# A change to a kernel

A Trainium2 kernel in Tile. Each change is traced through the code before it is run; then its result is given, and at the end why.

## The inputs

From the reference program:

~~~python
D_MODEL = 1024
BATCH = 1
SEQ = 1024
DEPTH = 1
HEAD_DIM = 64
FOX_HEADS = 8
NSA_HEADS = 8
NSA_KV_GROUPS = 2
NSA_REP = NSA_HEADS // NSA_KV_GROUPS
CMP_BLOCK = 32
CMP_STRIDE = 16
CMP_HIDDEN = 256
SLC_BLOCK = 64
SLC_TOPK = 16
WINDOW = 512
Q_BLOCK = 128
REL_BUCKETS = 32
REL_MAX_DIST = 128
D_FF = 4 * D_MODEL
RMS_EPS = 1e-6
NEG_INF = -1e30
FORCED_SCORE = 1e4
SCALE = HEAD_DIM ** -0.5
FOX_W = FOX_HEADS * HEAD_DIM
NSA_W = NSA_HEADS * HEAD_DIM
KV_W = NSA_KV_GROUPS * HEAD_DIM
IN_SPLITS = (FOX_W, FOX_W, FOX_W, FOX_HEADS,
             NSA_W, KV_W, KV_W, KV_W, KV_W, KV_W, KV_W, 3 * NSA_HEADS,
             D_MODEL, D_MODEL)
IN_WIDTH = sum(IN_SPLITS)
kernel_name = "hybrid_fox_nsa_gated_block"
_drawn_inputs = setup_inputs
def setup_inputs(seed: int = 0) -> dict:
    key = jax.random.key(seed)
    ks = jax.random.split(key, 20)
    def w(k, shape, fan_in):
        return jax.random.normal(k, shape, jnp.float32) * fan_in ** -0.5
    def gain(k, shape):
        return 1.0 + 0.05 * jax.random.normal(k, shape, jnp.float32)
    nrm = lambda k, shape: jax.random.normal(k, shape, jnp.float32)
    L = DEPTH
    return {
        "x": nrm(ks[0], (BATCH, SEQ, D_MODEL)),
        "rel_bias_table": 0.5 * nrm(ks[1], (REL_BUCKETS, NSA_HEADS)),
        "g_attn": gain(ks[2], (L, D_MODEL)),
        "w_in": w(ks[3], (L, D_MODEL, IN_WIDTH), D_MODEL),
        "b_forget": 3.0 + 0.5 * nrm(ks[4], (L, FOX_HEADS)),
        "cmp_pe_k": 0.5 * nrm(ks[5], (L, CMP_BLOCK, HEAD_DIM)),
        "cmp_w1_k": w(ks[6], (L, CMP_BLOCK * HEAD_DIM, CMP_HIDDEN), CMP_BLOCK * HEAD_DIM),
        "cmp_w2_k": w(ks[7], (L, CMP_HIDDEN, HEAD_DIM), CMP_HIDDEN),
        "cmp_pe_v": 0.5 * nrm(ks[8], (L, CMP_BLOCK, HEAD_DIM)),
        "cmp_w1_v": w(ks[9], (L, CMP_BLOCK * HEAD_DIM, CMP_HIDDEN), CMP_BLOCK * HEAD_DIM),
        "cmp_w2_v": w(ks[10], (L, CMP_HIDDEN, HEAD_DIM), CMP_HIDDEN),
        "w_br_fox": w(ks[11], (L, FOX_W, D_MODEL), FOX_W),
        "w_br_nsa": w(ks[12], (L, NSA_W, D_MODEL), NSA_W),
        "w_out": w(ks[13], (L, D_MODEL, D_MODEL), D_MODEL),
        "g_mlp": gain(ks[14], (L, D_MODEL)),
        "w_ff1": w(ks[15], (L, D_MODEL, D_FF), D_MODEL),
        "w_ff2": w(ks[16], (L, D_FF, D_MODEL), D_FF),
        "g_final": gain(ks[17], (D_MODEL,)),
    }
def setup_inputs(seed=0):
    import zlib
    import numpy as np
    out = dict(_drawn_inputs(seed))
    spreads = {}
    factors = {'g_attn': 3.498, 'cmp_pe_k': 7.772}
    for name, (base, spread) in spreads.items():
        noise = np.random.default_rng([zlib.crc32(name.encode()), seed]).standard_normal(out[name].shape)
        drawn = base * np.exp(spread * noise) if base else spread * noise
        out[name] = __import__('jax').numpy.asarray(drawn.astype(out[name].dtype))
    for name, factor in factors.items():
        out[name] = (out[name] * factor).astype(out[name].dtype)
    return out
~~~

## The kernel

This version passes the check below. Parts that the changes do not touch are left out, as marked.

~~~python
import math
from contextlib import ExitStack, nullcontext
import numpy as np
import concourse.bass as bass
import concourse.tile as tile
from concourse import mybir
from concourse.masks import make_identity
F32 = mybir.dt.float32
FR = mybir.dt.float32r
BF = mybir.dt.bfloat16
AF = mybir.ActivationFunctionType
OP = mybir.AluOpType
PSUM = bass.MemoryType.PSUM
DRAM = bass.MemoryType.DRAM
P = 128
T = 1024
D = 1024
NT = 8
H = 512
HD = 64
NH = 8
# ... lines 22 to 24 left out
CPAD = 64
# ... lines 26 to 47 left out
def ap(t, off, dims):
    return bass.AP(tensor=t.tensor, offset=t.offset + off, ap=dims)
class Steps:
    def __init__(self):
        self.steps, self.late, self.ws = [], [], []
    def add(self, cost, fn, w=None):
        if w is not None:
            self.ws.append((len(self.steps), w))
        self.steps.append((cost, fn))
        if cost:
            for e in self.late:
                e[0] -= cost
            while self.late and self.late[0][0] <= 0:
                _, c, f, w = self.late.pop(0)
                self.add(c, f, w)
    def after(self, wait, cost, fn, w=None):
        if self.late:
            wait = max(wait, self.late[-1][0])
        self.late.append([wait, cost, fn, w])
# ... lines 67 to 75 left out
    out, i, j, ca, cb = [], 0, 0, 0, 0
# ... lines 77 to 87 left out
    for _, f in steps:
        f()
MM = 216.0
TR = 108.0
class Kernel:
# ... lines 93 to 96 left out
    def pools(self):
        tc, ctx = self.tc, self.ctx
        self.cp = ctx.enter_context(tc.tile_pool(name="const", bufs=1))
        self.small = ctx.enter_context(tc.tile_pool(name="small", bufs=2))
        self.dp = ctx.enter_context(tc.tile_pool(name="dram", bufs=1, space=DRAM))
        self.ps = ctx.enter_context(tc.tile_pool(name="ps", bufs=1, space=PSUM))
        self.wp = ctx.enter_context(tc.tile_pool(name="wp", bufs=2))
        self.big = ctx.enter_context(tc.tile_pool(name="big", bufs=4))
        self.accs = self.ps.tile([P, H], F32, tag="A", bufs=1, name="accs")
        self.an = 0
    def psS(self, name):
        return self.ps.tile([P, H], F32, tag="S", bufs=3, name=name)
    def psT(self, name):
        return self.ps.tile([P, H], F32, tag="T", bufs=2, name=name)
    def psA(self, name):
        self.an ^= 1
        return self.accs[:, self.an * 256:self.an * 256 + 256]
    def psP(self, name):
        return self.ps.tile([P, H], F32, tag="Pj", bufs=2, name=name)
    def mm(self, *a, **k):
        self.last = self.nc.tensor.matmul(*a, **k)
    def tr(self, *a, **k):
        self.last = self.nc.tensor.transpose(*a, **k)
    def wadd(self, parts, name, shape=(8, P), pool=None, gates=False, now=False):
        self.wq.append((parts, name, shape, pool, gates))
        if now:
            self.place(len(self.wq) - 1)
        return len(self.wq) - 1
# ... lines 125 to 130 left out
        for _, w in sorted(st.ws):
# ... lines 132 to 160 left out
    RAW, SPL = 2, 3
    early = {}
    wcap = 3
    VT, VTN = 2, 3
    def wget(self, w):
        n = self.wpos[w]
        self.wload(n + 1)
        self.wsplit(n)
        self.wload(n + self.RAW)
        self.wsplit(n + 1)
        self.wload(n + 1 + self.RAW)
        return self.wdone[n]
# ... lines 173 to 194 left out
        rows = tmp.tile([32, P], F32, tag="ot", bufs=3, name="rows")
        nc.sync.dma_start(rows[0:16], a["cmp_pe_k"].rearrange("l (t s) d -> (l t) (s d)", s=2))
        nc.sync.dma_start(rows[16:32], a["cmp_pe_v"].rearrange("l (t s) d -> (l t) (s d)", s=2))
        pt = self.psA("rowsT")
# ... lines 199 to 223 left out
        return self.big.tile([P, 8, H], dtype, tag="big", name=name)
# ... lines 225 to 229 left out
    def turn_tile(self, y, half, j, name, psf=None):
        nc = self.nc
        hi, lo = self.hT[half]
# ... lines 233 to 241 left out
    def proj(self, st, n, half, name, done, psf=None, parts=1):
        nc = self.nc
        box = {}
# ... lines 245 to 261 left out
    def proj_half(self, st, n, half, name, done, psf=None):
# ... lines 263 to 269 left out
        one = self.small.tile([P, 1], F32, tag="ss", name="warm")
# ... lines 271 to 283 left out
        for _ in range(self.WARM):
# ... lines 285 to 287 left out
        gb = fp.tile([P, T], F32, tag="cb", bufs=1, name="g_attn_b")
# ... lines 289 to 291 left out
        self.wgate = self.wp.tile([P, 8, P], FR, tag="wh", bufs=self.SPL, name="wh_g")
# ... lines 293 to 327 left out
        q0, q1 = split(qs[0], self.AT0), split(qs[1], self.AT1_)
# ... lines 329 to 343 left out
        box = {}
# ... lines 345 to 366 left out
                self.gate = cp.tile([P, NT, 24], F32, name="gate")
# ... lines 368 to 402 left out
            on = self.att.tile([8, T], F32, tag="cb", bufs=1, name="on")
# ... lines 404 to 416 left out
        first = lambda: self.tc.high_priority(offset=self.PRIO)
# ... lines 418 to 425 left out
        for half in range(2):
# ... lines 427 to 435 left out
        pt = self.psA("rel")
# ... lines 437 to 441 left out
        self.farb = self.cp.tile([P, NH], F32, name="farb")
# ... lines 443 to 453 left out
        self.w_d = self.dp.tile([8, 32, 768], F32, name="w_d")
# ... lines 455 to 462 left out
        self.y_d = self.dp.tile([8, 16, 128], F32, name="y_d")
        nc.sync.dma_start(self.y_d, y)
    def q_pair(self, st, c0, name, out, bufs, psf=None):
        nc = self.nc
        n = self.wadd([(None, self.wcols(c0))], name)
        def done(half, ps):
            if half == 0:
                out["q"] = [self.att.tile([P, T], FR, tag="Q", bufs=bufs, name=f"Q{name}_{j}") for j in range(2)]
            c = slice(half * H, half * H + H)
            for j, q in enumerate(out["q"]):
                own = slice(64 * j, 64 * j + 64)
                oth = slice(64 - 64 * j, 128 - 64 * j)
                nc.scalar.activation(q[own, c], ps[own], AF.Copy, scale=-SCALE)
                nc.vector.scalar_tensor_tensor(q[oth, c], ps[own], -SCALE, q[own, c].bitcast(F32),
                                               OP.mult, OP.subtract)
        for half in range(2):
            self.proj_half(st, n, half, name, lambda ps, half=half: done(half, ps), psf)
    def k_pair(self, st, parts, name, alloc, late=None):
        nc = self.nc
        n = self.wadd(parts, name)
        box = {}
        def done(half, ps):
            if half == 0:
                box["k"] = alloc()
            c = slice(half * H, half * H + H)
            for j, (kk, ll) in enumerate(box["k"]):
                own = slice(64 * j, 64 * j + 64)
                oth = slice(64 - 64 * j, 128 - 64 * j)
                nc.scalar.copy(kk[own, c], ps[own])
                nc.scalar.copy(kk[oth, c], ps[own])
                nc.vector.tensor_sub(ll[own, c], ps[own], kk[own, c].bitcast(F32))
                nc.gpsimd.tensor_scalar(ll[oth, c], ll[own, c].bitcast(F32), 1.0, 1.0, op0=OP.mult, op1=OP.mult)
        for half in range(2):
# ... lines 496 to 502 left out
    def v_pair(self, st, parts, name, out, bufs, psf=None, pool=None):
        nc = self.nc
        n = self.wadd(parts, name, pool=pool)
        box = {}
        def done(half, ps):
            if half == 0:
                out["v"] = self.att.tile([P, NT, 2, P], FR, tag="V", bufs=bufs, name=f"V{name}")
            vt = self.att.tile([P, H], F32, tag="vt", bufs=self.VT, name=f"vt{name}{half}")
            nc.scalar.copy(vt, ps)
            box[half] = vt
# ... lines 513 to 521 left out
        for half in range(2):
# ... lines 523 to 527 left out
    def compress(self, st, c0, w1, w2, pecol, name, last):
        nc = self.nc
        n = self.wadd([(None, self.wcols(c0))], name)
        ns = [self.wadd([(None, w1[r * 512:r * 512 + 512, :].rearrange("(t p) j -> p t j", p=P))],
                        f"w1{name}{r}", shape=(4, 256)) for r in range(4)]
        box = {}
        def done(half, ps):
            if half == 0:
                box["eb"] = self.att.tile([P, 2, T], F32, tag="K", bufs=4, name=f"e_{name}")
                box["e"] = box["eb"][:, 0].rearrange("p (g m) -> p g m", g=2)
            pv = ps.rearrange("p (m s) -> p m s", s=2)
            for g in range(2):
                for s in range(2):
                    nc.scalar.copy(box["e"][64 * s:64 * s + 64, g, half * 256:half * 256 + 256],
                                   pv[64 * g:64 * g + 64, :, s])
# ... lines 543 to 585 left out
        for half in range(2):
            self.proj_half(st, n, half, name, lambda ps, half=half: done(half, ps))
        s1 = st[-1]
        s1.after(0, 0, lambda: blocks(0))
        for r in range(4):
            s1.after(s1.wait() + self.CW[0], 12 * 110, lambda r=r: mats(r), ns[r])
        s1.after(s1.wait() + self.CW[1], 2 * TR, turn)
        s1.after(s1.wait() + self.CW[1], 8 * 60, lambda: last(*box["hw"]))
# ... lines 594 to 596 left out
        self.vcmp = cp.tile([P, 2, P], FR, name="vcmp")
# ... lines 598 to 628 left out
        def done(half, ps):
            s = self.att.tile([P, H], F32, tag="vt", bufs=self.VT, name=f"sg{c0}_{f}{half}")
            nc.scalar.activation(s, ps, AF.Tanh, scale=0.5)
            nc.gpsimd.tensor_scalar(s, s, 0.5, 0.5, op0=OP.mult, op1=OP.add)
            nc.sync.dma_start(dst[f * P:(f + 1) * P, half * H:(half + 1) * H], s)
        for half in range(2):
# ... lines 635 to 644 left out
    def scores(self, steps, qf, kf, i, off, spans, name, done, diag=False):
# ... lines 646 to 672 left out
    def softmax(self, p, nm, name, gate=None):
        nc, sp = self.nc, self.small
        den = sp.tile([P, 1], F32, tag="den", bufs=8, name=f"den{name}")
        nc.scalar.activation(p, p, AF.Exp, bias=nm, scale=-1.0, accum_out=den)
        r = sp.tile([P, 1], F32, tag="rd", bufs=8, name=f"rd{name}")
        nc.vector.reciprocal(r, den)
        nc.gpsimd.tensor_scalar(p, p, r, 1.0 if gate is None else gate, op0=OP.mult, op1=OP.mult)
    def turn(self, blocks, dst, name, fold=None):
        nc = self.nc
        pt = self.psT(f"pt{name}")
# ... lines 683 to 685 left out
        th, tl = dst
        if fold is not None:
            up, dn = th[0:HD, fold], th[HD:P, fold]
# ... lines 689 to 693 left out
            src, th, tl = pt[:, rest], th[:, rest], tl[:, rest]
        else:
            src = pt[:, 0:n]
        if len(th.shape) == 3:
# ... lines 698 to 716 stand in the diff
    def row_tile(self, g, name):
# ... lines 718 to 724 stand in the diff
        state = {"first": True}
        def turn(c):
            blocks, alloc, uses, *fold = chunks[c]
            tiles = alloc()
            b = blocks()
            self.turn(b, tiles[0], f"{acc_name}_{c}", *fold)
# ... lines 731 to 745 stand in the diff
        for c in range(nch + 2):
            if c < nch:
                steps.append((4 * TR, lambda c=c: turn(c)))
            if c >= 2:
                steps.append((4 * 109, lambda c=c: mats(c - 2)))
        return steps
    def fox_unit(self, h, g, qf, kf, vf):
        nc = self.nc
        j = h % 2
        rows, s1 = {}, []
        def load_bias():
            if g == self.gorder[0]:
                self.cb = self.att.tile([P, T], F32, tag="cb", bufs=1, name=f"cb{h}")
# ... lines 759 to 761 left out
        for x, i in enumerate((2 * g, 2 * g + 1)):
            n = P * (i + 1)
            nm = f"f{h}_{i}"
            def dst(x=x, nm=nm):
# ... lines 766 to 772 left out
        chunks = []
        a = 2 * g
        def pt():
            th, tl = self.pt_tile(f"f{h}_{g}")
            return (th, tl), th, tl
        def dg():
            dh, dl = self.diag[self.dn % len(self.diag)]
            self.dn += 1
            return (dh[:, P:H], dl[:, P:H]), dh, dl
        for t in range(0, a, 2):
            chunks.append((lambda t=t: [blk(0, t), blk(1, t), blk(0, t + 1), blk(1, t + 1)], pt,
                           lambda b, t=t: [(v(t), b[1][:, 0:256], b[2][:, 0:256], 256),
                                           (v(t + 1), b[1][:, 256:512], b[2][:, 256:512], 256)]))
        chunks.append((lambda: [blk(1, a + 1), blk(0, a), blk(1, a)], dg,
# ... lines 787 to 793 stand in the diff
        for d in range(n):
            t = pool.tile([P, 2, H], FR, tag=f"diag{d}", bufs=1, name=f"diag{len(zs)}{d}")
            for z in zs:
                for x in range(2):
# ... lines 798 to 908 stand in the diff
                        [(start[min(u, len(units))], 1, cum[k]) for k, u in holds])
        def rate():
            done, lo, hi = cum[self.fed], 0.0, 1e9
            for t, kind, c in bounds:
                slope = (c - done) / max(t - self.att_ns, 500.0)
                if kind == 0 and c > done:
                    if slope > hi:
                        return hi
                    lo = max(lo, slope)
                elif kind == 1 and c >= done and t > self.att_ns:
                    if slope < lo:
                        return lo
                    hi = min(hi, slope)
            return lo
        def free():
            return self.fed < min([len(feed)] + [k for k, u in holds if self.unit < u])
        trail = []
# ... lines 926 to 931 stand in the diff
                with self.tc.issue_after(trail[0][1]):
                    feed[self.fed - 1][1]()
# ... lines 934 to 942 stand in the diff
                self.owed += c * rate()
                while free() and self.owed >= 0.5 * (cum[self.fed + 1] - cum[self.fed]):
                    one()
        prev, mark = [], 0.0
        for self.unit, (s1, s2, k) in enumerate(units + [([], [], len(feed))]):
            while self.fed < k:
# ... lines 949 to 951 left out
            while prev and free() and self.att_ns + cum[self.fed] - mark < (self.LAT if self.unit > 1 else self.LAT1):
                one()
            both = interleave(s1, prev, self.LEAD)
            at = max([i for i, x in enumerate(both) if any(x is y for y in s1)], default=-1) + 1
            emit(both[:at])
            mark = self.att_ns + cum[self.fed]
# ... lines 958 to 963 stand in the diff
    def attention(self):
        nc, tc, a = self.nc, self.tc, self.a
        self.of_d = self.dp.tile([512, T], F32, name="of_d")
        self.on_d = self.dp.tile([512, T], F32, name="on_d")
        self.ga_d = self.dp.tile([D, T], F32, name="ga_d")
        self.gb_d = self.dp.tile([D, T], F32, name="gb_d")
        def fox_qkv(st, p):
# ... lines 971 to 975 left out
            psf = self.psS if len(st) == 4 else None
# ... lines 977 to 984 left out
        pairs = [fox_qkv(qs4, 0)]
        for st in qs4:
            self.commit(st)
        gl = [(O_GA, f, self.ga_d) for f in range(8)] + [(O_GB, f, self.gb_d) for f in range(8)]
        dl, holds = [0], []
# ... lines 990 to 997 left out
        f0, f2, kvs, qs = Steps(), Steps(), [{}, {}], []
        two = lambda g, c0, c1: [(slice(0, HD), self.wcols(c0 + g * HD, HD)),
                                 (slice(HD, P), self.wcols(c1 + g * HD, HD))]
        def nsa_k(st, g, late=None):
            out = kvs[g]
            def alloc():
                kst = self.att.tile([P, 2, CPAD + T], FR, tag="KS", bufs=1, name=f"ks{g}")
# ... lines 1005 to 1014 left out
        def nsa_q(st, p):
            out = {}
            self.q_pair((st,), O_NQ + p * P, f"nq{p}", out, 4, None if p else self.psS)
            qs.append(out)
        nsa_k(f0, 0)
        nsa_q(f0, 0)
        nsa_v(f0, 0)
# ... lines 1022 to 1044 stand in the diff
        while gl:
            self.branch_gate((fa, fb), *gl.pop(0))
        f2.flush()
        base = len(f2.steps)
        f2.ws += [(base + i, w) for i, w in fa.ws]
        f2.steps += fa.steps
        f2.add(0, self.load_of)
# ... lines 1052 to 1066 stand in the diff
            self.att = fp
            self.phase_a([st.steps for st in qs4])
            self.make_diag(fp, 1, (0,))
            with tc.issue_after(self.turned[1]), tc.issue_after(self.last.ins):
# ... lines 1071 to 1079 left out
            units = []
            for h in range(NH):
                o, j = pairs[h // 2], h % 2
                for g in self.gorder:
                    units.append((*self.fox_unit(h, g, lambda o=o, j=j: o["q"][j], lambda o=o, j=j: o["k"][j],
                                                 lambda o=o: o["v"]), dl[h // 2]))
# ... lines 1086 to 1104 stand in the diff
                tail += f2.steps[k][0]
            self.attend(units, f2.steps[:k], holds2, {self.ON3: lambda: self.load_on((3,))})
            run(f2.steps[k:])
    NGATE = 6
    DM = 8000.0
# ... lines 1110 to 1156 stand in the diff
            nc.vector.tensor_mul(sg, ps, sg)
            nc.sync.dma_start(self.ga_d[f * P:(f + 1) * P, half * H:(half + 1) * H], sg)
        box = {}
        def stage(f, half):
            if f < self.FST:
                sg = self.att.tile([P, H], F32, tag="vt", bufs=self.VT, name=f"msf{f}{half}")
            else:
                if not box:
                    box["t"] = self.att.tile([P, 4, H], F32, tag="V", bufs=2, name="msf")
                sg = box["t"][:, 2 * (f % 2) + half]
            nc.sync.dma_start(sg, self.ga_d[f * P:(f + 1) * P, half * H:(half + 1) * H])
            return sg
        self.branch(st, self.a["w_br_fox"], stage, "f", lambda: self.of, done)
    def load_of(self):
        self.of = [self.big_tile(f"of{half}") for half in range(2)]
        self.load_o(self.of, self.of_d, range(4), "of")
    def merge(self):
# ... lines 1174 to 1178 left out
        xp = self.o4 = self.ctx.enter_context(tc.tile_pool(name="o4", bufs=8))
        box = {}
        mrg = [None, None]
        st = Steps()
        def done(f, half, ps, sg):
            sg, pf = sg
            nc.vector.tensor_mul(sg, ps, sg)
            nc.vector.tensor_add(sg, sg, pf)
            if mrg[half] is None:
                mrg[half] = (hx_tile(f"mh{half}") if half else self.big_tile("mh0"), hx_tile(f"ml{half}"))
            th, tl = (t[:, f] for t in mrg[half])
            nc.scalar.copy(th, sg)
            nc.vector.tensor_sub(tl, sg, th.bitcast(F32))
        def stage(f, half):
            if f < 2:
                if not box:
                    box["t"] = self.big_tile("msn", F32)
                c = 4 * f + 2 * half
                t = box["t"][:, c:c + 2]
            else:
                t = xp.tile([P, 2, H], F32, tag="o", name=f"msn{f}{half}")
            for x, d in enumerate((self.gb_d, self.ga_d)):
                nc.sync.dma_start(t[:, x], d[f * P:(f + 1) * P, half * H:(half + 1) * H])
            return t[:, 0], t[:, 1]
# ... lines 1203 to 1205 left out
        for r, blocks in enumerate(self.WO):
# ... lines 1207 to 1240 left out
            def part(n, i):
                u, ch = blocks[n]
                mine = [x for x in range(8) if blocks[x][1] == ch]
                first, last = n == mine[0], n == mine[-1]
                if first:
                    wide = (i < 2, ch == 1, ch == 0)[r]
                    acc[ch, i] = (self.psS if wide else self.psP)(f"wo{r}{ch}{i}")
                th, j = divmod(i, 4)
                wpart(acc[ch, i], mrg[th], wo[r, u, ch], 2 * u, slice(j * P, j * P + P), first, last)
                if last:
                    x1_done(i, ch, acc[ch, i])
# ... lines 1252 to 1265 left out
        def dest(key, j, alloc, whole=False):
# ... lines 1267 to 1325 left out
        done, self.defer = self.defer, None
# ... lines 1327 to 1332 left out
    WO = ([(u, ch) for ch in range(2) for u in range(4)],
# ... lines 1334 to 1339 left out
    LEADU = 4
# ... lines 1341 to 1370 left out
        hi = self.wp.tile([P, n, P], FR, tag="wh", bufs=self.SPL, name=f"w1h{u}{g}")
        lo = self.wp.tile([P, n, P], FR, tag="wl", bufs=self.SPL, name=f"w1l{u}{g}")
# ... lines 1373 to 1379 left out
            p, q = (self.wp.tile([P, 8, P], F32, tag="wr", bufs=self.RAW, name=f"ss{x}_{u}") for x in range(2))
# ... lines 1381 to 1424 left out
        def act(c, src=None):
            nc.scalar.activation(c, c if src is None else src, AF.Relu)
            nc.scalar.activation(c, c, AF.Square)
        def add(n, bank):
            self.added = nc.vector.tensor_add(U[n], U[bank], U[n]).ins
            act(U[n])
# ... lines 1431 to 1447 left out
            add_to("s1", nc.vector.tensor_add, "h21", "h22")
            add_to("s2", nc.vector.tensor_sub, "s1", "h11")
# ... lines 1450 to 1455 left out
        order = [(u, i) for u in range(self.LEADU) for i in range(2, 7)]
# ... lines 1457 to 1471 left out
    G = 4
# ... lines 1473 to 1477 left out
        W, ops, banks, box = {}, {}, {}, {"n": 0}
# ... lines 1479 to 1531 left out
        one = [self.psS, self.psS, self.psS, self.psX]
        two = [self.psT, self.psT, self.psP, self.psP]
# ... lines 1534 to 1595 left out
            x = self.wp.tile([P, D], F32, tag=tag, bufs=self.RAW if tag == "wr" else self.SPL, name=f"x2_{i}")
# ... lines 1597 to 1639 left out
def host_arrays(inputs):
    arrays = {}
    for name in _INS:
        a = np.ascontiguousarray(inputs[name])
        if name in _ONE_LAYER:
            a = a.reshape(a.shape[1:])
        arrays[name] = a
    arrays["onehot"] = bucket_onehot()
    return arrays
# ... lines 1649 to 1655 stand in the diff
        aps[name] = nc.dram_tensor(f"in_{name}_dram", a.shape, mybir.dt.from_np(a.dtype),
                                   kind="ExternalInput").ap()
    out = nc.dram_tensor("out_0_dram", (T, D), F32, kind="ExternalOutput").ap()
    with tile.TileContext(nc, schedule_with_timeline_sim=True) as tc:
# ... lines 1660 to 1662 left out
~~~

## The check

Each version is built for the chip and then run in the instruction-level simulator with its race detector on. The run must end, and the outputs must be finite and agree with the reference within bounds. A version can fail by a data race, a semaphore race, a deadlock, NaN or inf, wrong values, a read of memory that it has not written, or a refusal by the build. The simulator fills memory that was never written with NaN and refuses most reads of bytes that still belong to an earlier tile. Tile gives a tile its slot at its first write; tiles of one tag take their slots in the order in which the code first writes them, while other ready work may be reordered; a deadlock over slots is found when the kernel is built.

## Change 1, to the kernel above

~~~diff
--- before.py
+++ after.py
@@ -698,19 +698,22 @@
             src = src.rearrange("p (a b) -> p a b", b=th.shape[2])
         nc.scalar.copy(th, src)
         nc.vector.tensor_sub(tl, src, th.bitcast(F32))
-    def finish(self, pa, dst, j, q0, name):
-        nc = self.nc
-        own = slice(64 * j, 64 * j + 64)
-        oth = slice(64 - 64 * j, 128 - 64 * j)
+    def finish(self, pa, js, dst, q0, name):
+        nc = self.nc
         t = self.att.tile([P, 256], F32, tag="ot", bufs=3, name=f"ot{name}")
-        nc.scalar.copy(t[own], pa[oth])
-        nc.vector.tensor_add(t[own], pa[own], t[own])
+        for n, j in enumerate(js):
+            own = slice(64 * j, 64 * j + 64)
+            oth = slice(64 - 64 * j, 128 - 64 * j)
+            c = slice(256 * n, 256 * n + 256)
+            nc.scalar.copy(t[own], pa[oth, c])
+            nc.vector.tensor_add(t[own], pa[own, c], t[own])
+        rows = slice(64 * js[0], 64 * js[-1] + 64)
         if dst is not None:
-            nc.sync.dma_start(dst[:, q0:q0 + 256], t[own])
+            nc.sync.dma_start(dst[:, q0:q0 + 256], t[rows])
             return
         on, c = self.on[q0 // H], slice(q0 % H, q0 % H + 256)
-        nc.scalar.copy(on[own, 3, c], t[own])
-        nc.vector.tensor_sub(on[own, 7, c], t[own], on[own, 3, c].bitcast(F32))
+        nc.scalar.copy(on[rows, 3, c], t[rows])
+        nc.vector.tensor_sub(on[rows, 7, c], t[rows], on[rows, 3, c].bitcast(F32))
     def pt_tile(self, name):
         t = self.att.tile([P, 2, H], FR, tag="PT", bufs=3, name=f"PT{name}")
         return t[:, 0], t[:, 1]
@@ -718,7 +721,7 @@
         if g < 2:
             return self.att.tile([P, H], F32, tag="P0", bufs=2, name=name)
         return self.att.tile([P, T], F32, tag="P1", bufs=2, name=name)
-    def pv(self, chunks, acc_name, done):
+    def pv(self, chunks, acc_name, done, whole=False):
         nc = self.nc
         box = {}
         nch = len(chunks)
@@ -731,15 +734,16 @@
             box[c] = tiles
         def mats(c):
             if state["first"]:
-                box["acc"] = self.psA("acc" + acc_name)
+                box["acc"] = self.accs if whole else self.psA("acc" + acc_name)
             us = chunks[c][2](box[c])
             acc = box["acc"]
             for x, (w, th, tl, n) in enumerate(us):
                 end = c == nch - 1 and x == len(us) - 1
+                o = n(acc) if callable(n) else acc[:, 0:n]
                 if tl is not None:
-                    self.mm(acc[:, 0:n], w, tl, start=state["first"], stop=False)
+                    self.mm(o, w, tl, start=state["first"], stop=False)
                     state["first"] = False
-                self.mm(acc[:, 0:n], w, th, start=False, stop=end)
+                self.mm(o, w, th, start=False, stop=end)
             if c == nch - 1:
                 done(acc)
         steps = []
@@ -787,7 +791,7 @@
                        lambda b: [(v(a + 1), b[1][:, 0:256], b[2][:, 0:256], 256),
                                   (v(a), b[1][:, 256:512], b[2][:, 256:512], 256)]))
         dst = self.of_d[h * HD:(h + 1) * HD, :]
-        s2 = self.pv(chunks, f"f{h}_{g}", lambda acc: self.finish(acc, dst, j, g * 256, f"f{h}_{g}"))
+        s2 = self.pv(chunks, f"f{h}_{g}", lambda acc: self.finish(acc, (j,), dst, g * 256, f"f{h}_{g}"))
         return s1, s2
     def make_diag(self, pool, n, zs):
         self.diag, self.dn = [], 0
@@ -798,111 +802,108 @@
                     self.nc.gpsimd.tensor_scalar(t[:, x, z * P:(z + 1) * P], self.zero, 1.0, 1.0,
                                                  op0=OP.mult, op1=OP.mult)
             self.diag.append((t[:, 0], t[:, 1]))
-    def nsa_unit(self, h, g, qf, ksf, kwf, vf):
-        nc = self.nc
-        j, g_ = h % 2, h // 4
+    def nsa_unit(self, p, g, qf, ksf, kwf, vf):
+        nc = self.nc
+        g_ = p // 2
         rows, s1 = {}, []
+        a, b = 2 * g, 2 * g + 1
         def load_bias():
-            if g == self.order(h)[0]:
-                self.ww = self.att.tile([P, 640], F32, tag="ww", bufs=2, name=f"ww{h}")
-                for x in range(4):
-                    nc.sync.dma_start(self.ww[32 * x:32 * x + 32],
-                                      ap(self.w_d, h * 32 * 768 + 127 - 32 * x, [[767, 32], [1, 640]]))
-            rows["ww"] = self.ww
+            if g == self.order(p)[0]:
+                self.wc = self.att.tile([P, 2, 120], F32, tag="wcmp", bufs=2, name=f"wcmp{p}")
+                for x in range(8):
+                    nc.sync.dma_start(self.wc[16 * x:16 * x + 16],
+                                      ap(self.y_d, p * 4096 + 7 - x, [[128, 16], [2048, 2], [1, 120]]))
+                self.ww = []
+                for j in range(2):
+                    w = self.att.tile([P, 640], F32, tag="ww", bufs=3, name=f"ww{2 * p + j}")
+                    for x in range(4):
+                        nc.sync.dma_start(w[32 * x:32 * x + 32],
+                                          ap(self.w_d, (2 * p + j) * 32 * 768 + 127 - 32 * x, [[767, 32], [1, 640]]))
+                    self.ww.append(w)
+            rows["ww"], rows["wc"] = self.ww, self.wc
+        def row(kind, j, x, w, tag, nm):
+            if (kind, j, x) not in rows:
+                rows[kind, j, x] = self.att.tile([P, w], F32, tag=tag, bufs=2, name=nm)
+            return rows[kind, j, x]
         s1.append((0, load_bias))
-        a, b = 2 * g, 2 * g + 1
-        for x, i in enumerate((a, b)):
-            n = P * (i + 1)
-            nm = f"n{h}_{i}"
-            gt = lambda br, i=i: self.gate[:, i, 3 * h + br:3 * h + br + 1]
-            t0 = max(0, i - 4)
-            nw = P * (i + 1 - t0)
-            def dp(x=x, nm=nm):
-                if ("p", x) not in rows:
-                    rows["p", x] = self.row_tile(g, "p" + nm)
-                return rows["p", x]
-            def dw(x=x, nm=nm):
-                if ("w", x) not in rows:
-                    rows["w", x] = (self.att.tile([P, CPAD + 512], F32, tag="W0", bufs=2, name="w" + nm) if g < 2
-                                    else self.att.tile([P, CPAD + 640], F32, tag="W1", bufs=2, name="w" + nm))
-                return rows["w", x]
-            near = max(0, n - 2 * P)
-            spans = [(0, CPAD, "c", lambda i=i: self.wcmp[:, h, 56 - 8 * i:56 - 8 * i + CPAD],
-                      lambda dw=dw: dw()[:, 0:CPAD])]
-            if near:
-                spans.append((CPAD, CPAD + near, "s",
-                              lambda near=near: self.farb[:, h:h + 1].to_broadcast([P, near]), dp))
-            spans.append((CPAD + near, CPAD + n, "s", lambda n=n, near=near: rows["ww"][:, 640 - (n - near):640],
-                          lambda dp=dp, near=near: dp()[:, near:]))
-            def slc_done(m, x=x, n=n, nm=nm, gt=gt):
-                self.softmax(rows["w", x][:, 0:CPAD], m["c"], nm + "c", gt(0))
-                self.softmax(rows["p", x][:, 0:n], m["s"], nm + "s", gt(1))
-            self.scores(s1, qf, ksf, i, 0, spans, nm, slc_done)
-            self.scores(s1, qf, kwf, i, t0 * P,
-                        [(0, nw, "w", lambda nw=nw: rows["ww"][:, 640 - nw:640], lambda dw=dw: dw()[:, CPAD:])],
-                        nm + "w",
-                        lambda m, x=x, nw=nw, nm=nm, gt=gt: self.softmax(rows["w", x][:, CPAD:CPAD + nw], m["w"],
-                                                                         nm + "w", gt(2)))
-        sb = lambda x, t: rows["p", x][:, t * P:(t + 1) * P]
-        def wb(x, t):
+        for j in range(2):
+            h = 2 * p + j
+            for x, i in enumerate((a, b)):
+                n = P * (i + 1)
+                nm = f"n{h}_{i}"
+                gt = lambda br, i=i, h=h: self.gate[:, i, 3 * h + br:3 * h + br + 1]
+                t0 = max(0, i - 4)
+                nw = P * (i + 1 - t0)
+                big = g > 1
+                pw = P * ((3, 4), (7, 8))[big][x]
+                ww_ = CPAD + P * ((3, 4), (5, 5))[big][x]
+                dp = lambda j=j, x=x, pw=pw, nm=nm, big=big: row("p", j, x, pw, f"P{int(big)}{x}", "p" + nm)
+                dw = lambda j=j, x=x, w=ww_, nm=nm, big=big: row("w", j, x, w, f"W{int(big)}{x}", "w" + nm)
+                near = max(0, n - 2 * P)
+                spans = [(0, CPAD, "c", lambda i=i, j=j: rows["wc"][:, j, 56 - 8 * i:56 - 8 * i + CPAD],
+                          lambda dw=dw: dw()[:, 0:CPAD])]
+                if near:
+                    spans.append((CPAD, CPAD + near, "s",
+                                  lambda near=near, h=h: self.farb[:, h:h + 1].to_broadcast([P, near]), dp))
+                spans.append((CPAD + near, CPAD + n, "s",
+                              lambda n=n, near=near, j=j: rows["ww"][j][:, 640 - (n - near):640],
+                              lambda dp=dp, near=near: dp()[:, near:]))
+                def slc_done(m, j=j, x=x, n=n, nm=nm, gt=gt):
+                    self.softmax(rows["w", j, x][:, 0:CPAD], m["c"], nm + "c", gt(0))
+                    self.softmax(rows["p", j, x][:, 0:n], m["s"], nm + "s", gt(1))
+                q = lambda j=j: qf(j)
+                self.scores(s1, q, ksf, i, 0, spans, nm, slc_done)
+                self.scores(s1, q, kwf, i, t0 * P,
+                            [(0, nw, "w", lambda nw=nw, j=j: rows["ww"][j][:, 640 - nw:640],
+                              lambda dw=dw: dw()[:, CPAD:])], nm + "w",
+                            lambda m, j=j, x=x, nw=nw, nm=nm, gt=gt: self.softmax(
+                                rows["w", j, x][:, CPAD:CPAD + nw], m["w"], nm + "w", gt(2)))
+        sb = lambda j, x, t: rows["p", j, x][:, t * P:(t + 1) * P]
+        def wb(j, x, t):
             t0 = max(0, a + x - 4)
-            return rows["w", x][:, CPAD + (t - t0) * P:CPAD + (t - t0 + 1) * P]
-        cb = lambda x: rows["w", x][:, 0:P]
+            return rows["w", j, x][:, CPAD + (t - t0) * P:CPAD + (t - t0 + 1) * P]
+        cb = lambda j, x: rows["w", j, x][:, 0:P]
         vs = lambda t: vf()[:, t, 0, :]
         vw = lambda t: vf()[:, t, 1, :]
-        pairs = [(lambda t=t: vs(t), lambda t=t: [sb(0, t), sb(1, t)]) for t in range(0, a + 1)]
-        pairs += [(lambda t=t: vw(t), lambda t=t: [wb(0, t), wb(1, t)]) for t in range(max(0, a - 3), a + 1)]
-        pairs += [(lambda: self.vcmp[:, g_, :], lambda: [cb(0), cb(1)])]
-        single = a >= 4
+        four = [(0, 0), (0, 1), (1, 0), (1, 1)]
+        of = lambda x: (lambda acc: acc.rearrange("p (j x q) -> p j x q", j=2, x=2)[:, :, x])
+        two = lambda t: t.rearrange("p (j q) -> p j q", j=2)
+        def pt(nb):
+            th, tl = self.pt_tile(f"n{p}_{g}")
+            return (th[:, 0:nb], tl[:, 0:nb]), th, tl
         chunks = []
-        def pt(nb):
-            th, tl = self.pt_tile(f"n{h}_{g}")
-            return (th[:, 0:nb], tl[:, 0:nb]), th, tl
-        def dg():
-            dh, dl = self.diag[self.dn % len(self.diag)]
-            self.dn += 1
-            dv = lambda t: t.rearrange("p (a b) -> p a b", b=P)[:, 1::2, :]
-            return (dv(dh), dv(dl)), dh, dl
-        x = 0
-        while x < len(pairs) or single:
-            two = pairs[x:x + 2]
-            x += len(two)
-            one = len(two) < 2 and single
-            if one:
-                single = False
-            nb = len(two) * 256 + (P if one else 0)
-            fold = slice(256 * len(two) - 256, 256 * len(two)) if x == len(pairs) and two else None
-            def blocks(two=two, one=one):
-                r = [y for t in two for y in t[1]()]
-                return r + ([wb(0, a - 4)] if one else [])
-            def uses(bx, two=two, one=one, fold=fold):
-                r = []
-                for y, t in enumerate(two):
-                    c = slice(256 * y, 256 * y + 256)
-                    r.append((t[0](), bx[1][:, c], None if c == fold else bx[2][:, c], 256))
-                if one:
-                    c = slice(256 * len(two), 256 * len(two) + P)
-                    r.append((vw(a - 4), bx[1][:, c], bx[2][:, c], P))
-                return r
-            chunks.append((blocks, lambda nb=nb: pt(nb), uses, fold))
-        chunks.append((lambda: [sb(1, b), wb(1, b)], dg,
-                       lambda bx: [(vs(b), bx[1][:, 0:256], bx[2][:, 0:256], 256),
-                                   (vw(b), bx[1][:, 256:512], bx[2][:, 256:512], 256)]))
-        dst = self.on_d[h * HD:(h + 1) * HD, :] if h < NH - 1 else None
-        s2 = self.pv(chunks, f"n{h}_{g}", lambda acc: self.finish(acc, dst, j, g * 256, f"n{h}_{g}"))
+        for t in range(a + 1):
+            chunks.append((lambda t=t: [sb(j, x, t) for j, x in four], lambda: pt(H),
+                           lambda bx, t=t: [(vs(t), bx[1], bx[2], H)]))
+        for t in range(max(0, a - 3), a + 1):
+            chunks.append((lambda t=t: [wb(j, x, t) for j, x in four], lambda: pt(H),
+                           lambda bx, t=t: [(vw(t), bx[1], bx[2], H)]))
+        chunks.append((lambda: [cb(j, x) for j, x in four], lambda: pt(H),
+                       lambda bx: [(self.vcmp[:, g_, :], bx[1], None, H)], slice(0, H)))
+        if a >= 4:
+            chunks.append((lambda: [wb(j, 0, a - 4) for j in range(2)], lambda: pt(256),
+                           lambda bx: [(vw(a - 4), two(bx[1][:, 0:256]), two(bx[2][:, 0:256]), of(0))]))
+        chunks.append((lambda: [sb(0, 1, b), sb(1, 1, b), wb(0, 1, b), wb(1, 1, b)], lambda: pt(H),
+                       lambda bx: [(vs(b), two(bx[1][:, 0:256]), two(bx[2][:, 0:256]), of(1)),
+                                   (vw(b), two(bx[1][:, 256:H]), two(bx[2][:, 256:H]), of(1))]))
+        dst = None if (p, g) in self.KEEP else self.on_d[p * P:(p + 1) * P, :]
+        s2 = self.pv(chunks, f"n{p}_{g}", lambda acc: self.finish(acc, (0, 1), dst, g * 256, f"n{p}_{g}"), True)
         return s1, s2
+    KEEP = (3, 1), (3, 2)
     gorder = (3, 0, 2, 1)
-    gorder4 = (0, 3, 2, 1)
-    def order(self, h):
-        return self.gorder4 if h == 4 else self.gorder
+    norder = (0, 3, 1, 2)
+    def order(self, p):
+        return self.norder
     LAT = 2000.0
     def attend(self, units, feed, holds=(), calls={}):
         cum = [0.0]
         for c, _ in feed:
             cum.append(cum[-1] + c)
         start = [0.0]
+        wt = [(id(e), self.WS) for u in units for e in u[0]] + [(id(e), self.WV) for u in units for e in u[1]]
+        wt = dict(wt)
         for u in units:
-            start.append(start[-1] + sum(c for c, _ in u[0]) + sum(c for c, _ in u[1]))
+            start.append(start[-1] + self.WS * sum(c for c, _ in u[0]) + self.WV * sum(c for c, _ in u[1]))
         marks = [(start[v], u[2]) for v, u in enumerate(units)] + [(start[-1], len(feed))]
         self.fed, self.att_ns, self.owed = 0, 0.0, 0.0
         bounds = sorted([(max(t - self.DM * (k < len(feed)), 0.0), 0, cum[k]) for t, k in marks] +
@@ -926,6 +927,10 @@
         def one():
             self.owed -= cum[self.fed + 1] - cum[self.fed]
             self.fed += 1
+            if self.STATIC:
+                with self.tc.issue_after(self.last.ins):
+                    feed[self.fed - 1][1]()
+                return
             while len(trail) > 1 and trail[1][0] <= self.att_ns - self.SLACK:
                 trail.pop(0)
             if trail and trail[0][0] <= self.att_ns - self.SLACK:
@@ -934,9 +939,12 @@
             else:
                 feed[self.fed - 1][1]()
         def emit(steps):
-            for c, f in steps:
-                with self.tc.high_priority(offset=self.PRIO):
+            for e in steps:
+                c, f = e
+                with self.tc.high_priority(offset=self.PRIO), (
+                        self.tc.issue_after(self.last.ins) if self.STATIC else nullcontext()):
                     f()
+                c *= wt[id(e)]
                 self.att_ns += c
                 if c:
                     trail.append((self.att_ns, self.last.ins))
@@ -958,6 +966,8 @@
             emit(both[at:])
             prev = s2
     LAT1 = 8000.0
+    STATIC = False
+    WS, WV = 1.0, 1.0
     LEAD = 1.5
     PRIO = 1000
     SLACK = 5000.0
@@ -1022,23 +1032,22 @@
         self.commit(f0)
         nsa_q(f2, 1)
         f2.flush()
-        due, holds2 = [0] * 8 + [len(f2.steps)] * 8, []
+        due, holds2 = [0] * 4 + [len(f2.steps)] * 4, []
         while len(gl) > self.NGATE:
             self.branch_gate((f2,), *gl.pop(0))
         nsa_v(f2, 1)
         nsa_q(f2, 2)
         f2.flush()
         late = []
-        holds2.append((len(f2.steps), 15))
+        holds2.append((len(f2.steps), 7))
         nsa_k(f2, 1, late)
         f2.flush()
-        for g in self.gorder4:
+        for g in self.norder:
             due.append(late[g > 1])
-        due += [late[1]] * 4
-        holds2.append((late[0] - 1, 16))
+        holds2.append((late[0] - 1, 8))
         nsa_q(f2, 3)
         f2.flush()
-        due += [len(f2.steps)] * 8
+        due += [len(f2.steps)] * 4
         while len(gl) > 2:
             self.branch_gate((f2,), *gl.pop(0))
         fa, fb = Steps(), Steps()
@@ -1052,15 +1061,15 @@
         base = len(f2.steps)
         f2.ws += [(base + i, w) for i, w in fb.ws]
         f2.steps += fb.steps
-        holds2.append((len(f2.steps), 17))
+        holds2.append((len(f2.steps), 9))
         f2.add(0, lambda: self.load_on((0, 1)))
-        due[28] = len(f2.steps)
+        due[14] = len(f2.steps)
         base = len(f2.steps)
         self.branch_fox(f2)
         at = base + self.ON2
         f2.ws = [(i + (i >= at), w) for i, w in f2.ws]
         f2.steps.insert(at, (0, lambda: self.load_on((2,))))
-        holds2.append((at, 25))
+        holds2.append((at, 13))
         self.commit(f2)
         self.commit(f2)
         with tc.tile_pool(name="fox", bufs=2) as fp:
@@ -1086,19 +1095,14 @@
             self.attend(units, f1.steps, holds)
         with tc.tile_pool(name="nsa", bufs=2) as np_:
             self.att, self.VT = np_, self.VTN
-            self.make_diag(np_, 1, (0, 2))
-            self.wcmp = np_.tile([P, NH, 120], F32, tag="wcmp", bufs=1, name="wcmp")
-            for x in range(8):
-                nc.sync.dma_start(self.wcmp[16 * x:16 * x + 16],
-                                  ap(self.y_d, 7 - x, [[128, 16], [2048, NH], [1, 120]]))
             run(f0.steps)
             units = []
-            for h in range(NH):
-                o, j, kv = qs[h // 2], h % 2, kvs[h // 4]
-                for g in self.order(h):
-                    units.append((*self.nsa_unit(h, g, lambda o=o, j=j: o["q"][j], lambda kv=kv: kv["ks"],
-                                                 lambda kv=kv: kv["kw"], lambda kv=kv: kv["v"]),
-                                  due[4 * h + self.order(h).index(g)]))
+            for p in range(NH // 2):
+                o, kv = qs[p], kvs[p // 2]
+                for g in self.order(p):
+                    units.append((*self.nsa_unit(p, g, lambda j, o=o: o["q"][j], lambda kv=kv: kv["ks"],
+                                                 lambda kv=kv: kv["kw"], lambda kv=kv: kv["v"]), due[len(units)]))
+            self.WS, self.WV = 1.0, 1.0
             tail, k = 0.0, len(f2.steps)
             while tail < self.LEAVE:
                 k -= 1
@@ -1110,47 +1114,49 @@
     CW = 3000, 2000
     LEAVE = 7000.0
     ON2 = 24
-    ON3 = 31
+    ON3 = 15
     FST = 6
     def load_o(self, tiles, src, js, name):
         nc = self.nc
         for j in js:
-            r = slice(0, HD if name == "on" and j == 3 else P)
             for half, t in enumerate(tiles):
+                c = slice(0, H)
+                if name == "on" and j == 3:
+                    c = (slice(0, 256), slice(256, H))[half]
                 raw = self.att.tile([P, H], F32, tag="vt", bufs=self.VT, name=f"or{name}{half}{j}")
-                nc.sync.dma_start(raw[r], src[j * P:j * P + r.stop, half * H:(half + 1) * H])
-                nc.scalar.copy(t[r, j], raw[r])
-                nc.gpsimd.tensor_sub(t[r, 4 + j], raw[r], t[r, j].bitcast(F32))
+                nc.sync.dma_start(raw[:, c], src[j * P:(j + 1) * P, half * H + c.start:half * H + c.stop])
+                nc.scalar.copy(t[:, j, c], raw[:, c])
+                nc.gpsimd.tensor_sub(t[:, 4 + j, c], raw[:, c], t[:, j, c].bitcast(F32))
     def load_on(self, js):
         if 0 in js:
             self.on = [self.big_tile(f"on{half}") for half in range(2)]
         self.load_o(self.on, self.on_d, js, "on")
     def branch(self, st, wa, stage, name, of, done, wide=False):
         nc = self.nc
-        for f2 in range(4):
-            n = self.wadd([(None, wa[:, f2 * 256:f2 * 256 + 256].rearrange("(k p) c -> p k c", p=P))],
-                          f"br{name}{f2}", shape=(4, 256))
-            for fx in range(2):
-                for half in range(2):
-                    f = 2 * f2 + fx
-                    box = {}
-                    def part(i, f=f, fx=fx, half=half, n=n, box=box):
-                        hi, lo = self.wget(n)
-                        if i == 0:
-                            box["sg"] = stage(f, half)
-                            psf = self.psS if wide and (2 * f + half) % 5 > 1 else self.psP
-                            box["ps"] = psf(f"br{name}{f}{half}")
-                        o = of()[half]
-                        mm = [(w, k + d) for ks in ((0, 1, 2), (3,)) for w, d in ((lo, 0), (hi, 4), (hi, 0))
-                              for k in ks]
-                        for m in range(6 * i, 6 * i + 6):
-                            w, k = mm[m]
-                            self.mm(box["ps"], w[:, k % 4, fx * P:(fx + 1) * P], o[:, k],
-                                             start=m == 0, stop=m == 11)
-                        if i == 1:
-                            done(f, half, box["ps"], box["sg"])
-                    for i in range(2):
-                        st.add(6 * MM, lambda i=i, part=part: part(i), n)
+        ns = [self.wadd([(None, wa[:, f2 * 256:f2 * 256 + 256].rearrange("(k p) c -> p k c", p=P))],
+                        f"br{name}{f2}", shape=(4, 256)) for f2 in range(4)]
+        order = [(f, half) for f in range(8) for half in range(2)]
+        if wide:
+            order = [(f, half) for half in (0, 1) for f in range(4)] + [(f, half) for f in range(4, 8) for half in (0, 1)]
+        for x, (f, half) in enumerate(order):
+            n, fx, box = ns[f // 2], f % 2, {}
+            def part(i, f=f, fx=fx, half=half, n=n, box=box, x=x):
+                hi, lo = self.wget(n)
+                if i == 0:
+                    box["sg"] = stage(f, half)
+                    psf = self.psS if wide and x % 5 > 1 else self.psP
+                    box["ps"] = psf(f"br{name}{f}{half}")
+                o = of()[half]
+                mm = [(w, k + d) for ks in ((0, 1, 2), (3,)) for w, d in ((lo, 0), (hi, 4), (hi, 0))
+                      for k in ks]
+                for m in range(6 * i, 6 * i + 6):
+                    w, k = mm[m]
+                    self.mm(box["ps"], w[:, k % 4, fx * P:(fx + 1) * P], o[:, k],
+                                     start=m == 0, stop=m == 11)
+                if i == 1:
+                    done(f, half, box["ps"], box["sg"])
+            for i in range(2):
+                st.add(6 * MM, lambda i=i, part=part: part(i), n)
     def branch_fox(self, st):
         nc = self.nc
         def done(f, half, ps, sg):
@@ -1649,7 +1655,7 @@
 def kernel(**inputs):
     import concourse.bacc as _bacc
     from concourse.bass_utils import run_bass_kernel_spmd as _run
-    nc = _bacc.Bacc("TRN2", target_bir_lowering=False, num_devices=1)
+    nc = _bacc.Bacc("TRN2", target_bir_lowering=False, num_devices=1, dynamic_dma_scratch_size=256)
     arrays, aps = {}, {}
     for name, a in host_arrays(inputs).items():
         arrays[f"in_{name}_dram"] = a
~~~

### Trace

1. The hunks in order.
- `finish` takes `js`: it reads `pa[oth, c]` and `pa[own, c]` at 256-column offsets and stores `t[rows]`, tag `ot`.
- `pv` gains `whole` (all of `self.accs`, one PSUM bank) and callable output views.
- The fox caller passes `(j,)`.
- `nsa_unit` handles a head pair: tags `wcmp` (2), `ww` (3), `P00/P01/P10/P11`, `W00/W01/W10/W11` (2 each). PT serves every chunk and the diag tiles are gone.
- `KEEP` and `norder` are new. `attend` gains weights keyed by `id(e)` and a `STATIC` branch.
- `due`, `holds2` and `ON3` are rescaled from 32 units to 16.
- `load_o` loads column parts for j=3.
- `branch` gets a new order when `wide`.
- `dynamic_dma_scratch_size=256` is added.

2. `finish`. For fox, n=0 and c=0:256 on a 256-wide view, and rows are the head's own 64, as before. For a pair, j=0 gives t[0:64]=pa[64:128,0:256]+pa[0:64,0:256]. j=1 gives t[64:128]=pa[0:64,256:512]+pa[64:128,256:512]. All 128 rows are written before `t[rows]` is read. The destination `on_d[p*P:(p+1)*P]` has 128 rows. The add has one PSUM input and one SBUF input, which is legal for VectorE.

3. Accumulator columns. `four` orders blocks (j,x) = 00,01,10,11, so column = 256j+128x+q. That matches both `finish` and `"p (j x q)"`. `of(1)` selects columns 128:256 and 384:512, shape [128,2,128], and the moving operand `two(...)` has the same shape. Does the first matmul cover everything? Chunk 0 is `(vs(0), bx[1], bx[2], H)`, and its lo matmul has start=True over 512 columns. The Trainium skill's PSUM page says that start clears the bank's bits and later matmuls add where the bit is set, so the strided adds land on set bits. The x=0 columns get no stop=True, since the last matmul is `of(1)`. The same page says that flag has no observable effect on hardware, so the values stand there.

4. Could another start hit this bank in mid-unit? Units run `s2` one after another. The printed `psA` users outside `pv` ("rowsT", "rel") are setup. Reuse by the next unit follows `finish`'s reads in program order, and Tile tracks the one tile `accs`.

5. Block coverage. g=0: a=0, b=1; slc t=0, window t=0, cmp, then block b. g=1: widths n=384, 512 against pw=3P, 4P; windows 384, 512 against the same. g=2: n=640, 768 against 7P, 8P; window x=0 has t0=0, nw=640, and x=1 has t0=1, nw=640, which fit 5P. g=3: n=896, 1024 exactly fill. For a≥4, `wb(j,0,a-4)` is block 0 of x=0. The window loop t=a-3..a gives blocks 1..4 for x=0 and 0..3 for x=1; the last chunk takes block 4 of x=1. Nothing is missed or doubled. `cb` reads 0:128, and columns 64:128 are the first half-block of the window, written by scores and softmax. `s2` is emitted after its unit's `s1`.

6. The fold chunk now uses slice(0,512). The lines that treat `rest` are left out. The old g=0 had three pairs, so its last chunk already had fold slice(0,256) as the whole chunk, and an empty rest was already met. The width is the only difference visible.

7. Slots of row tiles. Each tag is written twice per unit (j=0,1) and has two slots. Order 0,3,1,2 alternates small, big, small, big, also over the pair border (g=2 to g=0). Unit u+2 reuses unit u's slots, and unit u's `s2` is emitted with unit u+1, before that. No circular wait. PT: at turn(c), tiles c-2 and c-1 are live and c takes the third slot, since mats(c-3) came before. `ww`: pair p+1 takes the free slot and that of head 2p, whose readers in `s1` of unit 4p+3 are already emitted. `wcmp` has two slots, and offset p*4096 equals 2p*2048.

8. SBUF sum in bytes. Old rows: P0 4096, P1 8192, W0 4608, W1 5632 = 22528. New: P 3072+4096+7168+8192 = 22528; W 3584+4608+5632+5632 = 19456; together 41984, so +19456. `wcmp` 3840 to 1920: -1920. Diag tile: -4096. `ww`: +2560. Net +16000. The scratch shrinks from 16384 to 256, freeing 16128. The new total is 128 bytes below the old one. Could a GpSimd DMA need that scratch? Every printed DMA is issued from `nc.sync`, and HWDGE has no SBUF ring by the skill's DMA page. Left-out lines could hold one; none is visible.

9. Unit schedule. `due` has 4+4+4+4=16 entries. norder gives late[0], late[1], late[0], late[1]; g=0,1 need only the first key half. A smaller later mark makes `while self.fed < k` a no-op. Hold 8 guards the single KS slot: its last readers are `s1` of unit 7. `load_on((0,1))` at unit 9 or later: `s2` of unit 7 went out in unit 8. `load_on((2,))` from 13: unit 11 went out in 12. ON3=15: (3,0) and (3,3) are units 12 and 13, emitted by 14. `due[14]` forces `self.on` to exist before `finish` of (3,1), emitted in 15.

10. Q2 reuses the q0 slots (bufs 4). Could it be fed before unit 3's scores? No hold forbids it, but `rate` caps the feed by the hold at start[7]. Q2 is the last item before that hold, after q1, the gates and nsa_v, so it falls past unit 4. This rests on pacing, as before.

11. KEEP: (3,1) has q0=256, so half 0, columns 256:512; (3,2) has q0=512, so half 1, columns 0:256. `load_o` for j=3 loads half 0 columns 0:256 and half 1 columns 256:512. These are exact complements, and no unwritten `on_d` bytes are read.

12. `emit` uses `wt[id(e)]`. `interleave` returns the same tuples, since the existing `any(x is y for y in s1)` relies on it. Weights 1.0 leave timing unchanged. With `STATIC` False the contexts do nothing, and `nullcontext` is imported.

13. Wide branch order visits ns0, ns0, ns1, ns1 for half 0, then ns0, ns0, ns1, ns1 again. At ns1, `wget` splits ns2, so ns0, ns1 and ns2 fill SPL=3 and ns0 survives. ns3 is split only at ns2, after the last ns0 read. Weight placement is in left-out lines; `self.commit(f2)` is called twice and each weight is already listed many times, which points to placement once per weight. `msn` slices by 4f+2half do not depend on order, and `mrg` still allocates half 0 first.

14. No printed line leads to a fault. The riskiest new accesses are the return to ns0 in `branch`, closed by SPL=3, and the SBUF growth, closed by 16000 < 16128. The left-out fold lines and weight placement keep some doubt. The forecast is a pass.

Verdict before the run: it passes the check (chance of passing: 77 in 100).

### Result

The version passed the check.

## Why change 1 passed

A near version deadlocked:

~~~text
DeadlockException: Deadlock detected!
Tile ks1_6914 (needed by I-6916, InstTensorScalarPtr from kernel.py::1006) is waiting for a slot of tag 'KS' of pool 'nsa' (bufs=1); all of that tag's slots are held by ks0_4049.
Tile ww3_5514 (needed by I-5515, InstDMACopy from kernel.py::820) is waiting for a slot of tag 'ww' of pool 'nsa' (bufs=3); all of that tag's slots are held by ww0_4244, ww1_4249, ww2_5509.
Tile wcmp2_6926 (needed by I-6927, InstDMACopy from kernel.py::814) is waiting for a slot of tag 'wcmp' of pool 'nsa' (bufs=2); all of that tag's slots are held by wcmp0_4235, wcmp1_5500.
[cut]
~~~

From that version to this one (the hunks that bear on the fault; 7 others are left out):

~~~diff
--- before.py
+++ after.py
@@ -839,5 +839,5 @@
                 ww_ = CPAD + P * ((3, 4), (5, 5))[big][x]
                 dp = lambda j=j, x=x, pw=pw, nm=nm, big=big: row("p", j, x, pw, f"P{int(big)}{x}", "p" + nm)
-                dw = lambda j=j, x=x, w=ww_, nm=nm, big=big: row("w", j, x, w, f"W{int(big)}{0 if big else x}", "w" + nm)
+                dw = lambda j=j, x=x, w=ww_, nm=nm, big=big: row("w", j, x, w, f"W{int(big)}{x}", "w" + nm)
                 near = max(0, n - 2 * P)
                 spans = [(0, CPAD, "c", lambda i=i, j=j: rows["wc"][:, j, 56 - 8 * i:56 - 8 * i + CPAD],
@@ -890,9 +890,9 @@
         s2 = self.pv(chunks, f"n{p}_{g}", lambda acc: self.finish(acc, (0, 1), dst, g * 256, f"n{p}_{g}"), True)
         return s1, s2
-    KEEP = (3, 2), (3, 1)
+    KEEP = (3, 1), (3, 2)
     gorder = (3, 0, 2, 1)
-    gorder4 = (0, 3, 2, 1)
+    norder = (0, 3, 1, 2)
     def order(self, p):
-        return self.gorder4 if p == 2 else self.gorder
+        return self.norder
     LAT = 2000.0
     def attend(self, units, feed, holds=(), calls={}):
~~~

The easiest place to break is the life of the row tiles in `nsa_unit`. A unit with g > 1 writes four W tiles (j = 0, 1 and x = 0, 1), and each is written and normalised in `s1` and last read in that unit's `s2`, which is emitted after all of its `s1`. `row` gives each tag `bufs=2`. The line `f"W{int(big)}{x}"` spreads the four over W10 and W11, two per tag.

The near version had `0 if big else x`, so all four asked for W10. The third, for j = 1, needs a slot freed only by an `s2` that cannot run before that tile is written. This is a certain cycle.

The rule comes from the code plus Tile's slot release after the last access. The printed message fits pair 0 never finishing: ww0, ww1, wcmp0 and ks0 are still held, so ww3, wcmp2 and ks1 wait. These are likely downstream, because the W10 entry would lie in the cut part.

The old order began with g = 3, so the first unit already hits it. `norder = (0, 3, 1, 2)` also keeps two units of one size from being neighbours, as 3, 2 were in `gorder4`. That arose only for p == 2, so it is not needed to explain this message; whether it would stall alone is not run. The two `KEEP` forms hold the same pairs.

On a chip. No chip run of this version is shown, and a pass in the simulator leaves that open.

The trace in hindsight. The forecast was right. Step 7 decided it: two writes per tag against two slots, with small and big units alternating, and the earlier `s2` emitted before reuse.

Recounted: four W tiles per unit over two tags; row tiles 41984 against 22528 bytes; net 16000 against 16128 freed; 16 `due` entries. All hold.

Steps 6, 12 and 13 rest partly on left-out lines (`rest` in `turn`, `interleave`, weight placement), and step 10 on pacing. The pass settles those doubts for this build and simulator run, along with the SBUF fit.

To carry over. When a unit of work is widened so that more tiles stay live until a later phase, count per tag the tiles written before the first release against `bufs`, evaluating the tag string for every branch, and check that neighbouring units do not claim the same tags too early.
